# A change to a kernel

A Trainium2 kernel in Tile. Each change is traced through the code before it is run; then its result is given, and at the end why.

## The inputs

From the reference program:

~~~python
D_MODEL = 1024
BATCH = 1
SEQ = 256
DEPTH = 1
HEAD_DIM = 64
N_HEADS_A = D_MODEL // (2 * HEAD_DIM)
N_HEADS_B = D_MODEL // (2 * HEAD_DIM)
WIDTH_A = N_HEADS_A * HEAD_DIM
WIDTH_B = N_HEADS_B * HEAD_DIM
MIX_WIDTH = WIDTH_A + WIDTH_B
N_IDX_HEADS = 8
IDX_DIM = 64
TOPK_MAX = 256
D_FF = 2816
N_BUCKETS = 32
MAX_DISTANCE = 128
SPARSE_BLOCK = 32
SB_BLOCK = 128
N_SUBLAYERS = 3
N_MOD = 3 * N_SUBLAYERS
EPS = 1e-6
IN_SIZES = [WIDTH_A, WIDTH_A, WIDTH_A, N_IDX_HEADS * IDX_DIM, IDX_DIM, N_IDX_HEADS,
            WIDTH_B, WIDTH_B, WIDTH_B]
IN_COLS = sum(IN_SIZES)
IN_SPLITS = list(np.cumsum(IN_SIZES)[:-1])
DEPTH_2 = 2
N_A = DEPTH_2 // 2
N_B = DEPTH_2 - N_A
DIFF_HEADS = 8
DIFF_HEAD_DIM = 64
DIFF_V_DIM = 2 * DIFF_HEAD_DIM
DIFF_QK_WIDTH = DIFF_HEADS * 2 * DIFF_HEAD_DIM
DIFF_V_WIDTH = DIFF_HEADS * DIFF_V_DIM
MLA_HEADS = 8
MLA_NOPE = 128
MLA_ROPE = 64
MLA_V = 128
Q_LORA = 384
KV_LORA = 256
D_FF_2 = 4 * D_MODEL
ROPE_THETA = 10000.0
SUBLN_EPS = 1e-5
def setup_inputs(seed=0):
    out = dict(first_inputs(seed))
    for name, value in second_inputs(seed + 1).items():
        if name != "x":
            out[name + "_2"] = value
    return out
def setup_inputs(seed=0):
    import zlib
    import numpy as np
    out = dict(_drawn_inputs(seed))
    spreads = {}
    factors = {'g_out_b': 3.159,
     'attn_norm_g_2': 3.169,
     'lambda_q2_2': 8.0,
     'lambda_k2_2': 6.884,
     'subln_g_2': 4.569,
     'kv_in_norm_g_2': 8.0,
     'kv_norm_g_2': 8.0,
     'q_norm_g_2': 8.0,
     'mlp_norm_g_2': 2.743,
     'final_norm_g_2': 7.879,
     'lambda_q1_2': 6.194,
     'lambda_k1_2': 3.055}
    for name, (base, spread) in spreads.items():
        noise = np.random.default_rng([zlib.crc32(name.encode()), seed]).standard_normal(out[name].shape)
        drawn = base * np.exp(spread * noise) if base else spread * noise
        out[name] = __import__('jax').numpy.asarray(drawn.astype(out[name].dtype))
    for name, factor in factors.items():
        out[name] = (out[name] * factor).astype(out[name].dtype)
    return out
~~~

## The kernel

This version passes the check below. Parts that the changes do not touch are left out, as marked.

~~~python
import math
from contextlib import ExitStack
import numpy as np
import concourse.bass as bass
import concourse.tile as tile
from concourse import mybir
from concourse._compat import with_exitstack
F32 = mybir.dt.float32
F32R = mybir.dt.float32r
BF16 = mybir.dt.bfloat16
AF = mybir.ActivationFunctionType
ALU = mybir.AluOpType
PSUM = bass.MemoryType.PSUM
DRAM = bass.MemoryType.DRAM
P = 128
S = 256
D = 1024
KD = D // P
NFF = 2816 // P
NFF2 = 4096 // P
NEG = -1.0e30
TAKEN = -3.0e38
TOPK = 64
EPS = 1e-6
SUBLN_EPS = 1e-5
LAMBDA_INIT = 0.8 - 0.6 * math.exp(-0.0)
WI_SCALE = 512.0 ** -0.5
MLA_SCALE = 192.0 ** -0.5
BIASW = 384
NR = 7
NW = 7
NW2 = 5
NW3 = 4
AHEAD = NR - 2
RAWC = 1024
GRP = 6
GRPO = 3
MF = 3
RATE = (0.5, 1.0, 1.0, 0.5)
YS = 2
TR = 2
MIXA = (10, 20, 20)
LOS = {("dqk", 1, 0): "pool", ("woa", 6): "dve", ("wdkv", 0): "pool"}
LASTA = 256
NW1 = 4
# ... lines 46 to 52 stand in the diff
MG = 1
NF = 4
NRAW = 7
M0 = 7
SPARE = (3, 3)
MSP = (2, 0)
MLE = 1
TQ = 1
YM = 2
C_C = 0
C_GPRE = 8
C_GOUTA = 32
C_GOUTB = 36
C_ATT = 40
C_MLP = 56
C_KVIN = 72
C_KV = 80
C_QN = 82
C_SUB = 85
C_KIDX = 86
C_BADA = 87
NCOLS = 160
K_ID = 0
K_CM = 128
K_L = 256
K_ROPE = 384
NKEPT = 640
K_SM = 640
NCONST = 768
def ffn_seq(M, start, grp, lead=0):
    ops, d = [], 0
    for m in range(start, M):
        ops.append(("up", m))
        for _ in range(0 if m < lead - 1 else 2 if m > start or not start else 0):
# ... lines 87 to 93 left out
def plan():
# ... lines 95 to 125 left out
    for a, b in (("qa", "ka"), ("qb", "kb")):
# ... lines 127 to 172 left out
def pack_stream(a):
# ... lines 174 to 178 left out
    o_qa, o_ka, o_va, o_qi, o_ki, _, o_qb, o_kb, o_vb = offs[:9]
    def ktiles(w):
        return w.reshape(w.shape[0] // P, P, w.shape[1]).transpose(1, 0, 2)
    def piece(key):
# ... lines 183 to 186 left out
        elif n == "f2":
            r = slice(256 * key[1], 256 * key[1] + 256)
# ... lines 189 to 199 left out
        elif n == "kiva":
            r = slice(P * key[1], P * key[1] + P)
            w = np.concatenate([w_in[r, o_ki:o_ki + 72], w_in[r, o_va:o_va + 512]], axis=1)
        elif n in ("qi", "qa", "ka", "qb", "kb"):
            o = {"qi": o_qi, "qa": o_qa, "ka": o_ka, "qb": o_qb, "kb": o_kb}[n] + P * key[1]
# ... lines 205 to 249 left out
def pack_cols(a):
# ... lines 251 to 254 left out
    for o, v in ((C_C, a["c"]), (C_GPRE, a["g_pre"]), (C_GOUTA, a["g_out_a"]), (C_GOUTB, a["g_out_b"]),
# ... lines 256 to 261 left out
def pack_const():
# ... lines 263 to 272 left out
    for t in range(2):
        r = slice(P * t, P * t + P)
# ... lines 275 to 284 left out
def model_kernel(ctx, tc, x, stream, cols, const, rows, relb, onehot, out):
    nc = tc.nc
    act, dve, pool, pe = nc.scalar, nc.vector, nc.gpsimd, nc.tensor
    cp = ctx.enter_context(tc.tile_pool(name="cp", bufs=1))
    rawp = ctx.enter_context(tc.tile_pool(name="rawp", bufs=NRAW))
    whp = ctx.enter_context(tc.tile_pool(name="whp", bufs=NR))
    wlp = ctx.enter_context(tc.tile_pool(name="wlp", bufs=NR))
    bigp = ctx.enter_context(tc.tile_pool(name="bigp", bufs=6))
    wk = ctx.enter_context(tc.tile_pool(name="wk", bufs=2))
    sm = ctx.enter_context(tc.tile_pool(name="sm", bufs=24))
    dp = ctx.enter_context(tc.tile_pool(name="dp", bufs=1, space=DRAM))
    accp = ctx.enter_context(tc.tile_pool(name="accp", bufs=4, space=PSUM))
    mmp = ctx.enter_context(tc.tile_pool(name="mmp", bufs=4, space=PSUM))
    ctx.enter_context(tc.manual_schedule())
    def big(dt, name):
        return bigp.tile([P, 8, S], dt, tag="big", name=name)
    def w1k(name):
        return wk.tile([P, D], F32, tag="w1k", name=name, bufs=NW1)
    def w512(name):
        return wk.tile([P, 512], F32, tag="w512", name=name, bufs=NW)
    def w256(name):
        return wk.tile([P, S], F32, tag="w256", name=name, bufs=NW2)
    def w128(name):
        return wk.tile([P, P], F32, tag="w128", name=name, bufs=NW3)
    def f_tiles(F, m, M):
        if M - GRP <= m < M - GRP + 2:
            if m == M - GRP:
                F["x"] = wk.tile([P, D], F32R, tag="w1k", name="fx", bufs=NW1)
            c = 512 * (m - M + GRP)
            F[m] = F["x"][:, c:c + S], F["x"][:, c + S:c + 2 * S]
        else:
            F[m] = (wk.tile([P, S], F32R, tag="fh", name="fh", bufs=NF),
                    wk.tile([P, S], F32R, tag="fl", name="fl", bufs=NF))
    def junk(n):
        return wk.tile([P, 512], BF16, tag="junk", name="junk", bufs=1)[:, 0:n]
# ... lines 320 to 323 left out
    def bank():
        return mmp.tile([P, 512], F32, tag="mm", name="mm")
    def new_n():
        return big(F32R, "nh"), big(F32R, "nl")
    def new_acc():
        return [[abank() for _ in range(2)] for _ in range(2)]
    def tk(t):
        return slice(t * P, (t + 1) * P)
    cl = cp.tile([P, NCOLS], F32, name="cl")
    nc.sync.dma_start(cl, cols)
    h = [cp.tile([P, D], F32, name=f"h{t}") for t in range(2)]
    for i in range(2):
        nc.sync.dma_start(h[0][:, 512 * i:512 * i + 512], x[tk(0), 512 * i:512 * i + 512])
# ... lines 337 to 352 left out
    cb = cp.tile([P, D], F32, name="cb")
# ... lines 354 to 360 left out
    items, _ = stream_offsets()
    st = {"i": 0, "l": 0, "w": 0, "rel": 0, "lo": "dve", "ahead": AHEAD}
    tiles = {}
    ada_acc = {}
    bg = []
    def load(key, n, off):
        raw = w1k("raw0") if key[0] == "ada" and key[1] < 2 else rawp.tile([P, RAWC], F32, tag="raw", name="raw")
        nc.sync.dma_start(raw[:, 0:n], stream[off:off + P * n].rearrange("(p w) -> p w", p=P))
        return raw[:, 0:n]
    def ada_item(key, raw):
        _, j, k = key
        i = j // 3
        if j % 3 < 2:
            dst, init, scale = (ac_b, cl[:, C_BADA + 8 * j + k:C_BADA + 8 * j + k + 1], 1.0) if j % 3 == 0 else \
                (ac_a, bpg[:, 8 * i + k:8 * i + k + 1], cl[:, C_GPRE + 8 * i + k:C_GPRE + 8 * i + k + 1])
            dve.tensor_tensor_reduce(out=raw, in0=raw, in1=cb, scale=scale, scalar=init, op0=ALU.mult, op1=ALU.add,
                                     accum_out=dst[:, i, k:k + 1])
        else:
            if k == 0:
                ada_acc[j] = w1k("ada")
# ... lines 381 to 384 left out
            dve.scalar_tensor_tensor(a, raw, sc[:, k:k + 1], a, op0=ALU.mult, op1=ALU.add)
            if k == 7:
                bg.append(ada_gate(j, a))
# ... lines 388 to 394 left out
        key, n, _ = items[st["i"]]
# ... lines 396 to 416 left out
        tiles[key] = (wh, wl)
# ... lines 418 to 428 left out
        for _ in range(n):
# ... lines 430 to 435 left out
    pending = []
    urgent = []
    def tick(rate=2):
        for g in [g for g in reversed(bg) if g in urgent] + [g for g in bg if g not in urgent]:
            if next(g, StopIteration) is StopIteration:
                bg.remove(g)
        while pending and rate and pending[0][0]():
            g = pending.pop(0)[1]
            next(g)
            bg.append(g)
            rate -= 1
        pump()
    def begin(g):
        if next(g, StopIteration) is not StopIteration:
            bg.append(g)
# ... lines 451 to 453 left out
    def mm(o, l, r, start=False):
        pe.matmul(o, l, r, start=start, stop=True, skip_group_check=True)
    def mode_a(o, w, c0, n, k, first):
        (wh, wl), (nh, nl) = w, n
        mm(o, wh[:, c0:c0 + P], nh[:, k, :], start=first)
        mm(o, wh[:, c0:c0 + P], nl[:, k, :])
        mm(o, wl[:, c0:c0 + P], nh[:, k, :])
    def mode_b(os, xh, xl, w, c0, N, first):
        wh, wl = w
        for j, o in enumerate(os):
            mm(o, xh, wh[:, c0 + j * N:c0 + j * N + N], start=first)
        for j, o in enumerate(os):
            mm(o, xh, wl[:, c0 + j * N:c0 + j * N + N])
        for j, o in enumerate(os):
            mm(o, xl, wh[:, c0 + j * N:c0 + j * N + N])
    def down(acc, x_, w, first):
        for t in range(2):
            mode_b(acc[t], x_[0][:, tk(t)], x_[1][:, tk(t)], w, 0, 512, first)
    class Tail:
        def __init__(self, acc, ws, xs, nspare=0, upfront=NR):
            self.acc, self.ws, self.xs, self.gone = acc, ws, xs, {}
            spare.extend(big(F32R, "spare") for _ in range(nspare))
            pump_n(upfront)
        def one(self, j, t, nn, part=slice(0, 512), own=None):
            x_, (wh, wl) = self.xs[j], self.ws[j]
            c = slice(512 * nn + part.start, 512 * nn + part.stop)
            o = (self.acc[t][nn] if own is None else own)[:, part]
            mm(o, x_[0][:, tk(t)], wh[:, c], start=own is not None and j == 0)
            mm(o, x_[0][:, tk(t)], wl[:, c])
            mm(o, x_[1][:, tk(t)], wh[:, c])
# ... lines 484 to 517 left out
    def transposes(src, n):
        tp = bank()
# ... lines 520 to 522 left out
    def gsplit(dh, dl, tp, g):
        act.activation(dh, tp, AF.Copy, scale=g)
        dve.scalar_tensor_tensor(dl, tp, g, dh.bitcast(F32), op0=ALU.mult, op1=ALU.subtract)
    def gsplits(dh, dl, tp, gcol):
        nb = dh.shape[1]
        for j in range(nb):
            act.activation(dh[:, j, :], tp[:, j * P:(j + 1) * P], AF.Copy, scale=cl[:, gcol + j:gcol + j + 1])
        for j in range(nb):
            dve.scalar_tensor_tensor(dl[:, j, :], tp[:, j * P:(j + 1) * P], cl[:, gcol + j:gcol + j + 1],
                                     dh[:, j, :].bitcast(F32), op0=ALU.mult, op1=ALU.subtract)
    def mod(i, k, y2, tp, on_act):
# ... lines 534 to 536 left out
        else:
            dve.tensor_scalar(y2, tp, a, b, op0=ALU.mult, op1=ALU.add)
    def evac_gain(n, t, hf, tp, gcol):
        gsplits(n[0][:, 4 * hf:4 * hf + 4, tk(t)], n[1][:, 4 * hf:4 * hf + 4, tk(t)], tp, gcol + 4 * hf)
    class Post:
# ... lines 542 to 544 left out
        def sq(self, nn):
            square_sum(self.acc[nn], D, self.ss[:, nn:nn + 1])
        def u_(self, nn):
            self.u[nn] = w512("u")
            dve.tensor_tensor(self.u[nn], self.acc[nn], self.G[:, nn * 512:(nn + 1) * 512], op=ALU.mult)
# ... lines 550 to 554 left out
        def c(self, nn):
            hs = half(self.t, nn)
            dve.scalar_tensor_tensor(hs, self.u[nn], self.r, hs, op0=ALU.mult, op1=ALU.add)
    class Pre1:
# ... lines 559 to 561 left out
        def stat(self, hf):
            square_sum(half(self.t, hf), D, self.ss[:, hf:hf + 1])
        def r_(self):
            self.r = inv_rms(self.ss)
        def yy(self, hf, on_act):
# ... lines 567 to 569 left out
            else:
                dve.tensor_scalar(self.y[hf], half(self.t, hf), self.r, None, op0=ALU.mult)
        def T(self, hf):
            self.tp[hf] = transposes(self.y[hf], 4)
        def y2_(self, a, b, on_act=False, psum=False):
            y = (bank() if psum else w512("y2"))[:, 0:(b - a) * P].rearrange("p (a b) -> p a b", b=P)
# ... lines 576 to 579 left out
        def hi(self, k):
            act.activation(self.n[0][:, k:k + 2, tk(self.t)], self.y2[k], AF.Copy)
        def lo(self, k):
            dve.tensor_tensor(self.n[1][:, k:k + 2, tk(self.t)], self.y2[k],
                              self.n[0][:, k:k + 2, tk(self.t)].bitcast(F32), op=ALU.subtract)
# ... lines 585 to 651 left out
    def enter_block2(tail, add, pres, first, stats=None, early=0, each=(0, 0, 0)):
# ... lines 653 to 658 left out
        def stat(t, hf):
            if stats is not None:
                square_sum(half(t, hf), D, stats[:, 2 * t + hf:2 * t + hf + 1])
# ... lines 662 to 693 left out
        last = (bank(), bank()) if pres[1:] else (abank(), abank())
        for i in range(2):
            for j in range(2):
                c = slice((2 * i + j) * P, (2 * i + j + 1) * P)
                pe.transpose(last[i][:, j * P:(j + 1) * P], half(1, 1)[:, c], ident)
        def e11(pre):
            for n_, g in pre:
                for i in range(2):
                    k = slice(4 + 2 * i, 6 + 2 * i)
                    gsplits(n_[0][:, k, tk(1)], n_[1][:, k, tk(1)], last[i], g + 4 + 2 * i)
# ... lines 704 to 707 left out
    def enter_diff(tail, add, n, g, first, aside):
        def T(t):
            return [transposes(half(t, hf), 4) for hf in range(2)]
        def E(t, tps):
            for hf in range(2):
                evac_gain(n, t, hf, tps[hf], g)
        tail.go(0, 0)
        add(0, 0)
        tail.go(0, 1)
        add(0, 1)
        aside(0)
        m = len(tail.ws) - 2
        tail.t1(0, m)
        tps = T(0)
        tail.t1(m)
        E(0, tps)
        add(1, 0)
        add(1, 1)
        first[0]()
        tps = T(1)
        first[1]()
        E(1, tps)
        aside(1)
    sc = cp.tile([P, 8], F32, name="sc")
    act.activation(sc, cl[:, C_C:C_C + 8], AF.Silu)
    ac_a = cp.tile([P, 3, 8], F32, name="ac_a")
    ac_b = cp.tile([P, 3, 8], F32, name="ac_b")
    bpg = cp.tile([P, 24], F32, name="bpg")
    G = {}
    def ada_gate(j, a):
        i = j // 3
        gp = w1k("gp")
# ... lines 740 to 746 stand in the diff
            yield
        g = wk.tile([P, D], F32, tag="G", name="G", bufs=1)
        for n in range(2):
            c = slice(n * 512, (n + 1) * 512)
            ps = bank()
            if j in GSP:
                mm(ps, onesr, ah[:, c], start=True)
                mm(ps, onesr, al[:, c])
            else:
                mm(ps, ones, a[:, c], start=True)
            dve.scalar_tensor_tensor(g[:, c], ps, 1.0 if i == 1 else 0.5, gp[:, c], op0=ALU.mult, op1=ALU.mult)
        G[i] = g
    def swiglu(ps, fh, fl):
        sg = w256("sg")
        act.activation(sg, ps[:, 0:S], AF.Silu)
        dve.tensor_tensor(sg, sg, ps[:, S:2 * S], op=ALU.mult)
        def split():
            act.activation(fh, sg, AF.Copy)
            dve.tensor_tensor(fl, sg, fh.bitcast(F32), op=ALU.subtract)
        return split
    class Ffn2:
        def __init__(self, n):
            self.n, self.ps, self.F, self.sg = n, [None, None], {}, [None, None]
        def mul(self, t, qs):
            if self.ps[t] is None:
                self.ps[t] = abank()
            for q in qs:
                proj_b(self.ps, ("f2",), self.n, q, 512, 2, (t,))
                if t:
                    st["rel"] += 1
                if t and q < 3:
                    tick()
        def act(self, t):
# ... lines 780 to 782 left out
            dve.tensor_tensor(sg, sg, ps[:, S:2 * S], op=ALU.mult)
        def out(self, t):
# ... lines 785 to 789 left out
            for m in range(2):
                act.activation(F[m][0][:, tk(t)], tp[:, m * P:(m + 1) * P], AF.Copy)
            for m in range(2):
                dve.tensor_tensor(F[m][1][:, tk(t)], tp[:, m * P:(m + 1) * P], F[m][0][:, tk(t)].bitcast(F32),
                                  op=ALU.subtract)
    def ffn_steps(f, n, start, F, acc, ps0=None):
        for op, m in ffn_seq(NFF, start, GRP):
            if op == "up":
                ps = ps0 if m == start and ps0 is not None else bank()
# ... lines 799 to 817 left out
    def start_ffn():
        n = new_n()
        yT = big(F32, "yT")
        dve.scalar_tensor_tensor(bpg.rearrange("p (a b) -> p a b", b=8),
                                 cl[:, C_BADA:C_BADA + 72].rearrange("p (a b) -> p a b", b=24)[:, :, 8:16], 1.0,
                                 cl[:, C_GPRE:C_GPRE + 24].rearrange("p (a b) -> p a b", b=8), op0=ALU.add, op1=ALU.mult)
        cps = [bank() for _ in range(2)]
        for k in range(8):
            mm(cps[k // 4][:, k % 4 * P:k % 4 * P + P], cl[:, C_C + k:C_C + k + 1].broadcast_to([P, P]), ident,
               start=(k % 4 == 0))
        raws.append(load(*items[0]))
        for i in range(2):
            nc.sync.dma_start(h[1][:, 512 * i:512 * i + 512], x[tk(1), 512 * i:512 * i + 512])
# ... lines 831 to 836 left out
        for hf in range(2):
            square_sum(half(0, hf), D, ss[0][:, hf:hf + 1])
# ... lines 839 to 841 left out
        for hf in range(2):
            dve.tensor_scalar(ys[0][hf], half(0, hf), r0, None, op0=ALU.mult)
        for hf in range(2):
            dve.tensor_tensor_reduce(out=ys[1][hf], in0=half(1, hf), in1=half(1, hf), scale=1.0 / D, scalar=0.0,
                                     op0=ALU.mult, op1=ALU.add, accum_out=ss[1][:, hf:hf + 1])
# ... lines 847 to 851 left out
        tps = [bank() for _ in range(4)]
# ... lines 853 to 865 left out
        def first(k, q):
# ... lines 867 to 871 left out
            for ps_, ms in groups:
                for i, (a, b) in enumerate(ps_):
                    for m in ms:
                        mm(acc[m][:, q * S:q * S + S], a[:, m * P:m * P + P], b[:, k, :],
# ... lines 876 to 884 left out
        acc = [abank() for _ in range(4)] + [bank() for _ in range(M0 - 4)]
# ... lines 886 to 903 left out
        Fh, Fl = big(F32R, "Fh"), big(F32R, "Fl")
        F = {m: (Fh[:, m, :], Fl[:, m, :]) for m in range(M0)}
        ps = bank()
# ... lines 907 to 915 left out
    def mlp(l, tail, add, next_rr):
        n = new_n()
        F = {}
        first_ps = [bank() for _ in range(0)]
# ... lines 920 to 922 left out
        def relu2(m, ps):
            f_tiles(F, m, NFF2)
            rl, ff = w256("rl"), w256("ff")
            act.activation(rl, ps[:, 0:S], AF.Relu)
            dve.tensor_tensor(ff, rl, rl, op=ALU.mult)
# ... lines 928 to 932 left out
        def chunk(m, ks):
            if m not in pb:
                pb[m] = bank()
# ... lines 936 to 949 left out
        for _ in range(MF):
# ... lines 951 to 953 left out
        for t in range(2):
            r = rms_of([half(t, 0), half(t, 1)], D)
            r2 = cp.tile([P, 1], F32, name=f"r2_{l}_{t}")
            dve.tensor_tensor(r2, r, r, op=ALU.mult)
            rr.append(r2)
        acc = new_acc()
        for op, m in ffn_seq(NFF2, 0, GRP, MF):
            if op == "up":
                if m < MF:
                    continue
                ps = bank()
# ... lines 965 to 976 left out
        def add_out(t, nn, part=slice(0, 512), own=None):
            hs = half(t, nn)[:, part]
            dve.scalar_tensor_tensor(hs, (acc[t][nn] if own is None else own)[:, part], rr[t], hs, op0=ALU.mult, op1=ALU.add)
        return tail, add_out
    def position_bias(biasT):
        for _ in range(12):
            yield
# ... lines 984 to 988 left out
        for i in (1, 2):
            pool.tensor_scalar(cmaskw[:, i * P:(i + 1) * P], cmask, -1.0, None, op0=ALU.mult)
        ps = bank()
        mm(ps[0:8, 0:BIASW], rb, oh, start=True)
# ... lines 993 to 996 left out
        for _ in range(6):
            yield
        wide = dp.tile([P, 8 * BIASW], F32, name="wide")
        nc.scalar.dma_start(wide, scr.rearrange("h u -> (h u)").unsqueeze(0).broadcast_to([P, 8 * BIASW]))
        for _ in range(2):
            yield
        nc.scalar.dma_start(biasT, bass.AP(wide.tensor, wide.offset + P - 1, [[8 * BIASW - 1, P], [BIASW, 8], [1, S]]))
    def proj_b(ps, name, n, q, N, per, ts, rel=True):
        w = weights(*name, q)
        for t in ts:
            for kk in range(per):
                k = per * q + kk
                mode_b([ps[t][:, 0:N]], n[0][:, k, tk(t)], n[1][:, k, tk(t)], w, N * kk, N, k == 0)
    def half_rows(pss, f, start):
        for t, c0, W in BLK:
            for j in range(2):
                mm(pss[j][:, c0:c0 + W], *f(slice(64 * j, 64 * j + 64), t, W), start=start and t == 1)
    BLK = ((1, 0, S), (0, S, P))
    def mixers(tail, acc0, biasT):
# ... lines 1016 to 1018 left out
        def kiva(k, t):
# ... lines 1020 to 1022 left out
            mode_b([A[t][:, 0:292], B[t][:, 0:292]], nh[:, k, tk(t)], nl[:, k, tk(t)], w, 0, 292, k == 0)
# ... lines 1024 to 1030 left out
            kiva(k, 1)
            if k < 7:
                st["rel"] += 1
                pump(3)
        st["ahead"] = 3
        va = w1k("va").rearrange("p (a b) -> p a b", a=2)
        flags = {}
        kiT = cp.tile([P, S], F32, name="kiT")
        wis = [cp.tile([P, 8], F32, name=f"wi{t}") for t in range(2)]
        def keys():
            kd = []
            rs = [rms_of([A[t][:, 0:64]], 64) for t in range(2)]
            for t in range(2):
                dve.tensor_scalar(wis[t], A[t][:, 64:72], WI_SCALE, None, op0=ALU.mult)
                act.activation(va[:, t, 0:220], A[t][:, 72:292], AF.Copy)
                kt = w128("kt")
                for j in range(2):
                    dve.tensor_scalar(kt[:, 64 * j:64 * j + 64], A[t][:, 0:64], rs[t], None, op0=ALU.mult)
                kd.append(kt)
            for t in range(2):
                act.activation(va[:, t, 220:512], B[t][:, 0:292], AF.Copy)
            yield
            tp = bank()
            for t in range(2):
                pe.transpose(tp[:, tk(t)], kd[t], ident)
            act.activation(kiT, tp[:, 0:S], AF.Copy, scale=cl[:, C_KIDX:C_KIDX + 1])
        begin(keys())
        st["rel"] += 1
        pump()
        qiT = w1k("qiT").rearrange("p (a b) -> p a b", a=4)
        z = [w256("z0"), w256("z1")]
        dve.memset(z[1][:, 0:P], 0.0)
        dve.tensor_copy(z[0][:, 0:P], cmask)
# ... lines 1064 to 1081 stand in the diff
        def topk():
            st["lo"] = "pool"
            for i in range(TOPK // 8):
                m8 = [small(8) for _ in range(2)]
                for t in (1, 0):
                    W = P * (t + 1)
                    dve.max(m8[t], z[t][:, 0:W])
                for t in (1, 0):
                    W = P * (t + 1)
                    dve.match_replace(out=z[t][:, 0:W], in_to_replace=m8[t], in_values=z[t][:, 0:W], imm_value=TAKEN)
                if i % TR == TR - 1:
                    yield
            st["lo"] = "dve"
            yield
            for t in (1, 0):
                W = P * (t + 1)
                sel = w256("sel")
                dve.tensor_scalar(sel[:, 0:W], z[t][:, 0:W], TAKEN, NEG, op0=ALU.not_equal, op1=ALU.mult)
                if t == 1:
                    dve.tensor_copy(selb[t][:, 0:P], sel[:, 0:P])
                dve.tensor_tensor(selb[t][:, W - P:W], sel[:, W - P:W], cmask, op=ALU.add)
            for _ in range(YS):
                yield
            flags["sel"] = True
        for m in range(4):
            ps = abank() if m else bank()
            w = weights("qi", m)
            for k in range(8):
# ... lines 1110 to 1116 stand in the diff
            rs = [rms_of(parts[t], 512) for t in range(2)]
            ys = []
            for t in range(2):
                y = w512("yo")
                c = 0
                for p_ in parts[t]:
                    dve.tensor_scalar(y[:, c:c + p_.shape[-1]], p_, rs[t], None, op0=ALU.mult)
                    c += p_.shape[-1]
# ... lines 1125 to 1130 stand in the diff
        def dsa_pair(m):
            qk = flags["qa", m]
            rsum = small(4)
            es = []
            pss = [abank() for _ in range(2)]
            for j in range(2):
                for t, c0, W in BLK:
                    mm(pss[j][:, c0:c0 + W], identb, selb[t][:, 0:W], start=(t == 1))
            half_rows(pss, lambda pr, t, W: (qk[pr, 0, tk(t)], qk[pr, 1, 0:W]), False)
            for j in range(2):
                hd = 2 * m + j
                ps = pss[j]
                s = w512("s")
                mx, nm = small(2), small(2)
                for t, c0, W in BLK:
                    c = slice(c0, c0 + W)
                    dve.tensor_tensor_reduce(out=s[:, c], in0=ps[:, c], in1=biasT[:, hd, S - W:S], scale=1.0,
                                             scalar=-3.0e38, op0=ALU.add, op1=ALU.max, accum_out=mx[:, t:t + 1])
                dve.tensor_scalar(nm, mx, -1.0, None, op0=ALU.mult)
                for t, c0, W in BLK:
                    c = slice(c0, c0 + W)
# ... lines 1152 to 1158 stand in the diff
                pT = w512("pT")
                act.activation(pT[:, 0:3 * P], tp[:, 0:3 * P], AF.Copy)
                pTs.append(pT)
            yield
            op = bank()
            for j in range(2):
                hd = 2 * m + j
                for i, (t, b) in enumerate(((1, 0), (1, 1), (0, 0))):
                    mm(op[:, (2 * t + j) * 64:(2 * t + j) * 64 + 64], pTs[j][:, i * P:(i + 1) * P],
                       va[:, b, hd * 64:hd * 64 + 64], start=(j == 0 and i == 0))
            rs = small(4)
            dve.reciprocal(rs, rsum)
            for t in range(2):
                dve.tensor_tensor(oa[:, t * 512 + m * P:t * 512 + m * P + P].rearrange("p (a b) -> p a b", a=2),
                                  op[:, tk(t)].rearrange("p (a b) -> p a b", a=2),
                                  rs[:, 2 * t:2 * t + 2].unsqueeze(2).broadcast_to([P, 2, 64]), op=ALU.mult)
            n_done["a"] += 1
            if n_done["a"] == 4:
                flags["da"] = big(F32R, "da")
                bg.append(mix_out([[oa[:, 0:512]], [oa[:, 512:1024]]], C_GOUTA, flags["da"]))
        aTs = {}
        def sb_pair(m):
            qk = flags["qb", m]
            zs = [bank() for _ in range(2)]
            for ps in zs:
                mm(ps[:, 0:P], identb, smaskb, start=True)
                mm(ps[:, S:S + P], identb, smaskb)
            for a, b in ((0, S), (P, S)):
                for j, ps in enumerate(zs):
                    pr = slice(64 * j, 64 * j + 64)
                    mm(ps[:, 2 * a:2 * a + b - a], qk[pr, 1, a:a + P], qk[pr, 0, a:b])
            sps = []
            for j in range(2):
                na, sp = w512("na")[:, 0:3 * P], w512("sp")
                act.activation(na, zs[j][:, 0:3 * P], AF.Abs)
                act.activation(na, na, AF.Exp, scale=-1.0)
                act.activation(na, na, AF.Ln, bias=1.0)
                dve.scalar_tensor_tensor(sp[:, 0:3 * P], zs[j][:, 0:3 * P], 0.0, na, op0=ALU.max, op1=ALU.add)
                sps.append(sp)
            yield
            for j in range(2):
                ps, sp, hd = zs[j], sps[j], 2 * m + j
                mm(ps[:, 0:S], lneg, sp[:, 0:S])
                mm(ps[:, P:S], nones, sp[:, S:S + P])
                mm(ps[:, S:S + P], lneg, sp[:, S:S + P])
                if hd % 4 == 0:
                    aTs["t"] = big(F32, "aTs").rearrange("p a b -> p (a b)")
                aT = aTs["t"][:, (hd % 4) * 3 * P:(hd % 4) * 3 * P + 3 * P]
                act.activation(aT, ps[:, 0:3 * P], AF.Exp)
                aTs[hd] = aT
        def qk_proj(a, b, m):
            ps = abank()
            qk = w512("qk").rearrange("p (a b) -> p a b", a=2)
            for j, name in enumerate((a, b)):
                w = weights(name, m)
                for k in range(8):
                    mode_a(ps[:, j * S:(j + 1) * S], w, k * P, n, k, k == 0 and j == 0)
                if j:
                    act.activation(qk[:, 0, :], ps[:, 0:S], AF.Copy, scale=0.125)
                    act.activation(qk[:, 1, :], ps[:, S:2 * S], AF.Copy)
                    flags[a, m] = qk
                done(1)
# ... lines 1221 to 1227 stand in the diff
            qk_proj("qb", "kb", m)
        vb = w1k("vb").rearrange("p (a b) -> p a b", a=2)
        ps = [abank() for _ in range(2)]
        for q in range(4):
            proj_b(ps, ("vb",), n, q, 512, 2, (0, 1))
            if q == 3:
                for t in range(2):
                    act.activation(vb[:, t, :], ps[t], AF.Copy)
            done()
        acc = new_acc()
        st["ahead"] = AHEAD
        while C_GOUTA not in flags:
            tick()
        da = flags["da"]
        db = big(F32R, "db")
        xs = [(d[:, k, :], d[:, 4 + k, :]) for d in (da, db) for k in range(4)]
        for k in range(2):
            down(acc, xs[k], weights("wout", k), k == 0)
            done()
            if k == 0:
                while 7 not in aTs:
                    tick()
                ops = [bank() for _ in range(2)]
                for hd in range(8):
                    o, aT = ops[hd // 4], aTs[hd]
                    c = slice(hd * 64, hd * 64 + 64)
                    b = hd % 4 * 64
                    mm(o[:, b:b + 64], aT[:, 0:P], vb[:, 0, c], start=(hd % 4 == 0))
                    mm(o[:, S + b:S + b + 64], aT[:, P:S], vb[:, 0, c])
                    mm(o[:, S + b:S + b + 64], aT[:, S:S + P], vb[:, 1, c])
                g = mix_out([[ops[0][:, t * S:(t + 1) * S], ops[1][:, t * S:(t + 1) * S]] for t in range(2)], C_GOUTB, db)
                next(g)
        next(g, None)
        st["lo"] = "dve"
        return Tail(acc, [weights("wout", k) for k in range(2, 8)], xs[2:], 2), acc
    def rope_tabs(t, r, name):
        cs = cp.tile([P, 2, 64], F32, name=name)
        dve.tensor_scalar(cs.rearrange("p a b -> p (a b)"), kc[:, K_ROPE + P * t:K_ROPE + P * t + P], r, None,
                          op0=ALU.mult)
# ... lines 1267 to 1269 left out
    def rope(o, ps, nh_, cs, room=None):
        t1, t2 = room or (w512("t1"), w512("t2"))
        t1, t2 = (x_[:, 0:64 * nh_].rearrange("p (a b) -> p a b", b=64) for x_ in (t1, t2))
        src = ps.rearrange("p (a b) -> p a b", b=64)
        dve.tensor_tensor(t1, src, cs[:, 0:1, :].broadcast_to([P, nh_, 64]), op=ALU.mult)
        for a, b in ((0, 32), (32, 0)):
            dve.tensor_tensor(t2[:, :, a:a + 32], src[:, :, b:b + 32], cs[:, 1:2, a:a + 32].broadcast_to([P, nh_, 32]),
                              op=ALU.mult)
        ROPE_E.tensor_tensor(o.rearrange("p (a b) -> p a b", b=64), t1, t2, op=ALU.add)
    def softmax_bank(s, ps, su, o=None):
        mn = small(2)
        for t, c0, W in BLK:
            dve.tensor_tensor_reduce(out=s[:, c0:c0 + W], in0=ps[:, c0:c0 + W], in1=cmaskw[:, c0:c0 + W], scale=1.0,
                                     scalar=3.0e38, op0=ALU.add, op1=ALU.min, accum_out=mn[:, t:t + 1])
        for t, c0, W in BLK:
            act.activation((s if o is None else o)[:, c0:c0 + W], s[:, c0:c0 + W], AF.Exp, bias=mn[:, t:t + 1],
# ... lines 1286 to 1288 left out
    def lambdas():
        dve.tensor_scalar(gsub, cl[:, C_SUB:C_SUB + 1], (1.0 - LAMBDA_INIT) * math.sqrt(128.0), None, op0=ALU.mult)
        jk = w128("ljk")[:, 0:64]
        d, e = small(2), small(2)
        for i in range(2):
            dve.tensor_tensor_reduce(out=jk, in0=lamin[:, 128 * i:128 * i + 64], in1=lamin[:, 128 * i + 64:128 * i + 128],
                                     scale=1.0, scalar=0.0, op0=ALU.mult, op1=ALU.add, accum_out=d[:, i:i + 1])
        act.activation(e, d, AF.Exp)
        dve.scalar_tensor_tensor(nlam, e[:, 1:2], -LAMBDA_INIT, e[:, 0:1], op0=ALU.add, op1=ALU.subtract)
    def diff_attention(tail, add):
# ... lines 1299 to 1307 left out
        def aside(t):
# ... lines 1309 to 1312 left out
            r = rms_of([half(t, 0), half(t, 1)], D)
# ... lines 1314 to 1319 left out
        flags = {}
        QKs = {}
        oT = []
        tmp = big(F32, "ropes").rearrange("p (a c) b -> p a (c b)", c=2)
        def qk_finish(j, ps):
            QK = w1k("QK").rearrange("p (a b) -> p a b", a=4)
# ... lines 1326 to 1330 left out
            yield
            yield
            for t in range(2):
                tp = transposes(ros[t], 4).rearrange("p (a b) -> p a b", a=4)
                act.activation(QK[:, 0:2, tk(t)], tp[:, 0:2, :], AF.Copy, scale=-0.125)
                act.activation(QK[:, 2:4, tk(t)], tp[:, 2:4, :], AF.Copy)
            yield
            QKs[j] = QK
        def head(hd):
            QK, c = QKs[hd // 2], hd % 2
            su = small(4)
            e = []
            pss = [bank() for _ in range(2)]
            half_rows(pss, lambda pr, t, W: (QK[pr, c, tk(t)], QK[pr, 2 + c, 0:W]), True)
            for j in range(2):
                s = w512("s")
                softmax_bank(s, pss[j], [su[:, 2 * j + t:2 * j + t + 1] for t in range(2)], pss[j] if j else None)
                e.append(pss[j] if j else s)
            for _ in range(YH[0]):
                yield
            inv, cf = small(4), small(2)
            dve.reciprocal(inv, su)
            for t in range(2):
                dve.tensor_scalar(cf[:, t:t + 1], su[:, t:t + 1], nlam, inv[:, 2 + t:3 + t], op0=ALU.mult, op1=ALU.mult)
            for t, c0, W in BLK:
                cc = slice(c0, c0 + W)
                dve.scalar_tensor_tensor(e[0][:, cc], e[1][:, cc], cf[:, t:t + 1], e[0][:, cc], op0=ALU.mult, op1=ALU.add)
            for _ in range(YH[1]):
                yield
# ... lines 1360 to 1362 left out
            for _ in range(YH[2]):
                yield
            while ("v", hd // 4) not in flags:
                yield
            op = bank()
            ec = slice(hd * P, (hd + 1) * P)
            mm(op[:, 0:P], aT[:, S:S + P], v[:, 0, ec], start=True)
            mm(op[:, P:S], aT[:, 0:P], v[:, 0, ec])
            mm(op[:, P:S], aT[:, P:S], v[:, 1, ec])
            ss, va_, r = small(2), small(2), small(2)
            for t in range(2):
                square_sum(op[:, tk(t)], 128, ss[:, t:t + 1], scale=inv[:, t:t + 1])
            EPE.tensor_scalar(va_, ss, 128.0 * SUBLN_EPS, None, op0=ALU.add)
            rsqrt(r, va_)
            for _ in range(YH[4]):
                yield
            ys = []
            for t in range(2):
                y = w128("yd")
                dve.tensor_scalar(y, op[:, tk(t)], r[:, t:t + 1], inv[:, t:t + 1], op0=ALU.mult, op1=ALU.mult)
                ys.append(y)
            for _ in range(YH[3]):
                yield
            tp = bank()
            for t in range(2):
                pe.transpose(tp[:, tk(t)], ys[t], ident)
            gsplit(oT[0][:, hd, :], oT[1][:, hd, :], tp[:, 0:S], gsub)
            flags["o", hd] = True
        for hd in range(8):
            urgent.append(head_lazy(head, hd))
            pending.append((lambda hd=hd: hd // 2 in QKs, urgent[-1]))
        for q in range(4):
            proj_b(ps0, ("dqk", 0), n, q, 512, 2, (1,))
            if q == 3:
                bg.append(qk_finish(0, ps0))
            done(1)
        oT.extend(new_n())
        v = big(F32, "v10").rearrange("p (t a) b -> p t (a b)", t=2)
        for part in ("v0", "qk1", "qk2", "qk3", "v1"):
            j = int(part[-1])
            ps = [abank() for _ in range(2)]
            for q in range(4):
                proj_b(ps, ("d" + part[:-1], j), n, q, 512, 2, (0, 1))
                if q == 3:
                    if part[0] == "v":
                        for t in range(2):
                            act.activation(v[:, t, 512 * j:512 * j + 512], ps[t], AF.Copy, scale=rk[t])
                        flags["v", j] = True
                    else:
                        bg.append(qk_finish(j, ps))
                done(1)
        return attention_out("woa", oT, flags)
    def head_lazy(f, hd):
        g = f(hd)
        yield from g
    def attention_out(name, oT, flags):
        acc = new_acc()
        xs = [(oT[0][:, k, :], oT[1][:, k, :]) for k in range(8)]
        for k in range(8 - GRPO):
            while ("o", k) not in flags:
# ... lines 1423 to 1425 left out
        while ("o", 6) not in flags:
            tick(1)
        tail = Tail(acc, [weights(name, k) for k in range(8 - GRPO, 8)], xs[8 - GRPO:], 0, 0)
        for t in range(2):
            if ("o", 7) not in flags:
                tail.go(t, 0, 0, GRPO - 1)
                tick(1)
        while ("o", 7) not in flags:
# ... lines 1434 to 1438 left out
    def latent_attention(tail, add):
# ... lines 1440 to 1446 left out
        def kv_rest():
# ... lines 1448 to 1454 left out
            dve.tensor_scalar(ev, vh, EPS, None, op0=ALU.mult)
# ... lines 1456 to 1461 left out
        flags = {}
        krT = cp.tile([P, S], F32, name="krT")
        def lora(ps, nb, gcol, name, extra=None):
            d = big(F32R, name)
# ... lines 1466 to 1470 left out
            for t in range(2):
                c = w512("c")[:, 0:nb * P]
                dve.tensor_scalar(c, ps[t][:, 0:nb * P], r[:, t:t + 1], None, op0=ALU.mult)
# ... lines 1474 to 1476 left out
            for _ in range(3 if extra else 2):
                yield
            for t in range(2):
                tp = transposes(cs[t], nb)
                gsplits(d[:, 0:nb, tk(t)], d[:, 4:4 + nb, tk(t)], tp, gcol)
            flags[name] = (d[:, 0:nb, :], d[:, 4:4 + nb, :])
            if extra:
                yield
# ... lines 1485 to 1493 left out
        def kr_b():
            tp = bank()
            for t in range(2):
                pe.transpose(tp[:, tk(t)], krs[t], ident)
            act.activation(krT, tp[:, 0:S], AF.Copy)
        for q in range(4):
            if q > 2:
                kv_down((q,))
            if q == 3:
                bg.append(lora(kps, 2, C_KV, "ckv", (kr_a, kr_b)))
# ... lines 1504 to 1506 left out
        for q in range(4):
            proj_b(qps, ("wdq",), n1, q, 384, 2, (0, 1))
            if q == 3:
                bg.append(lora(qps, 3, C_QN, "cq"))
            done()
        while "ckv" not in flags:
            tick()
        ckv = flags["ckv"]
        v = big(F32, "v10").rearrange("p (t a) b -> p t (a b)", t=2)
        vps = [[abank(), abank()], [bank(), bank()]]
# ... lines 1517 to 1523 left out
        knT = big(F32, "knT")
        def k_nope(q):
            w = weights("ukn", q)
            for i in range(2):
# ... lines 1528 to 1531 left out
                hd = 4 * q + 2 * i
                act.activation(knT[:, hd:hd + 2, :], ps.rearrange("p (a b) -> p a b", a=2), AF.Copy)
            flags["kn", q] = True
            done(1)
        k_nope(0)
        while "cq" not in flags:
            tick(1)
        cq = flags["cq"]
        qrT = w1k("qrT").rearrange("p (a b) -> p a b", a=4)
        qnT = big(F32, "qnT")
        ps = [abank() for _ in range(2)]
        tq = [kc[:, K_ROPE + P * t:K_ROPE + P * t + P].rearrange("p (a b) -> p a b", a=2) for t in range(2)]
        def q_rope():
# ... lines 1545 to 1549 left out
            yield
            yield
            for t in range(2):
                tp = transposes(ros[t], 4)
                act.activation(qrT[:, :, tk(t)], tp.rearrange("p (a b) -> p a b", a=4), AF.Copy, scale=-MLA_SCALE)
            flags["qr"] = True
        for i in range(2):
            w = weights("uqr", i)
            for k in ((0, 1), (2,))[i]:
                for t in range(2):
                    mode_b([ps[t]], cq[0][:, k, tk(t)], cq[1][:, k, tk(t)], w, 512 * (k % 2), 512, k == 0)
            if i == 1:
                bg.append(q_rope())
            done(1)
        oT = new_n()
        def pair(m):
            su = small(4)
            lgs = [bank() for _ in range(2)]
            for j in range(2):
                for t, c0, W in BLK:
                    mm(lgs[j][:, c0:c0 + W], qnT[:, 2 * m + j, tk(t)], knT[:, 2 * m + j, 0:W], start=(t == 1))
            half_rows(lgs, lambda pr, t, W: (qrT[pr, m, tk(t)], krT[pr, 0:W]), False)
# ... lines 1572 to 1577 left out
            for j in range(2):
                dve.reciprocal(rs[:, 2 * j:2 * j + 2], su[:, 2 * j:2 * j + 2])
                for t, c0, W in BLK:
                    c = slice(c0, c0 + W)
                    dve.tensor_scalar(es[j][:, c], es[j][:, c], rs[:, 2 * j + t:2 * j + t + 1], None, op0=ALU.mult)
            for _ in range(YM):
                yield
            aTs = []
            for j in range(2):
                tp = bank()
# ... lines 1588 to 1592 left out
            yield
            op = bank()
            for j, aT in enumerate(aTs):
                ec = slice((2 * m + j) * P, (2 * m + j + 1) * P)
                mm(op[:, j * S:(j + 1) * S], v[:, 0, ec], aT[:, 0:S], start=(j == 0))
                mm(op[:, j * S + P:(j + 1) * S], v[:, 1, ec], aT[:, S:S + P])
# ... lines 1599 to 1601 left out
            for j in range(2):
                flags["o", 2 * m + j] = True
        for m in range(4):
            pending.append((lambda m=m: "qr" in flags and ("qn", m) in flags and ("kn", m // 2) in flags,
                            head_lazy(pair, m)))
        def q_nope(q):
# ... lines 1608 to 1613 left out
            flags["qn", q] = True
# ... lines 1615 to 1620 left out
        return attention_out("wob", oT, flags)
    n, F, ps = start_ffn()
    biasT = big(F32, "biasT")
    bg.append(position_bias(biasT))
# ... lines 1625 to 1636 left out
    def f2_out():
        yield
        yield
# ... lines 1640 to 1650 left out
    tail, add = diff_attention(tail, add_post)
    tail, add = mlp(0, tail, add, None)
    tail, add = latent_attention(tail, add)
    tail, add = mlp(1, tail, add, None)
    fg = w1k("fg")
    nc.gpsimd.dma_start(fg, rows[:, 3072:4096].broadcast_to([P, 1024]))
    ss = small(2)
    ahead = slice(0, LASTA)
    add(1, 1, ahead)
    for nn in range(2):
        tail.go(0, nn)
        add(0, nn)
        square_sum(half(0, nn), D, ss[:, nn:nn + 1])
    r = inv_rms(ss)
    for nn in range(2):
        o = w512("fo")
        c = slice(nn * 512, (nn + 1) * 512)
        dve.scalar_tensor_tensor(o, half(0, nn), r, fg[:, c], op0=ALU.mult, op1=ALU.mult)
        nc.sync.dma_start(out[tk(0), c], o)
    ss = small(3)
    hg = [w512("hg") for _ in range(2)]
    own = bank()
    for i, (nn, part) in enumerate(((0, slice(0, 512)), (1, ahead), (1, slice(LASTA, 512)))):
        c = slice(512 * nn + part.start, 512 * nn + part.stop)
# ... lines 1675 to 1682 left out
        square_sum(h[1][:, c], D, ss[:, i:i + 1])
        (pool if i < 2 else dve).tensor_tensor(hg[nn][:, part], h[1][:, c], fg[:, c], op=ALU.mult)
# ... lines 1685 to 1692 left out
    nc.scalar.dma_start(out[tk(1), 0:512], o[0])
    dve.tensor_scalar(o[1], hg[1], r, None, op0=ALU.mult)
    nc.sync.dma_start(out[tk(1), 512:1024], o[1])
def kernel(**inputs):
# ... lines 1697 to 1702 left out
    arrays = {
        "in_x_dram": np.ascontiguousarray(a["x"].reshape(S, D)),
# ... lines 1705 to 1713 left out
    args.append(nc.dram_tensor("out_0_dram", (S, D), F32, kind="ExternalOutput").ap())
# ... lines 1715 to 1717 left out
    return r.results[0]["out_0_dram"].reshape(1, S, D)
~~~

## The check

Each version is built for the chip and then run in the instruction-level simulator with its race detector on. The run must end, and the outputs must be finite and agree with the reference within bounds. A version can fail by a data race, a semaphore race, a deadlock, NaN or inf, wrong values, a read of memory that it has not written, or a refusal by the build. The simulator fills memory that was never written with NaN and refuses most reads of bytes that still belong to an earlier tile. Tile gives a tile its slot at its first write; tiles of one tag take their slots in the order in which the code first writes them, while other ready work may be reordered; a deadlock over slots is found when the kernel is built.

## Change 1, to the kernel above

~~~diff
--- before.py
+++ after.py
@@ -46,7 +46,7 @@
 EL1 = ((1, 2), 1)
 EL2 = ((0, 1), 0)
 G4 = 7
-GSP = {2: 1, 8: 1}
+GSP = {2: 1, 5: 1, 8: 1}
 LO0 = "pool"
 YH = (1, 1, 1, 1, 1)
 EACH = (1, 1, 1)
@@ -740,7 +740,11 @@
         nc.sync.dma_start(gp, rows[:, 1024 * i:1024 * i + 1024].broadcast_to([P, 1024]))
         if j in GSP:
             yield
-            ah, al = (wk.tile([P, D], F32R, tag="w1k", name=x_, bufs=NW1) for x_ in ("ah", "al"))
+            if j == 5:
+                ab = big(F32R, "ab").rearrange("p a b -> p (a b)")
+                ah, al = ab[:, 0:D], ab[:, D:2 * D]
+            else:
+                ah, al = (wk.tile([P, D], F32R, tag="w1k", name=x_, bufs=NW1) for x_ in ("ah", "al"))
             act.activation(ah, a, AF.Copy)
             (pool if GSP[j] else dve).tensor_tensor(al, a, ah.bitcast(F32), op=ALU.subtract)
         for _ in range(4):
@@ -1064,18 +1068,26 @@
         dve.tensor_copy(z[1][:, P:S], cmask)
         selb = [cp.tile([P, S], BF16, name=f"selb{t}") for t in range(2)]
         def scores(m):
+            b1, b0 = [bank() for _ in range(2)], bank()
+            for i in range(2):
+                for j in range(2):
+                    pr = slice(64 * j, 64 * j + 64)
+                    mm(b1[i][:, j * S:(j + 1) * S], qiT[pr, m + i, tk(1)], kiT[pr, 0:S], start=(j == 0))
+            for i in range(2):
+                for j in range(2):
+                    pr = slice(64 * j, 64 * j + 64)
+                    c = (2 * i + j) * P
+                    mm(b0[:, c:c + P], qiT[pr, m + i, tk(0)], kiT[pr, 0:P], start=(i == 0 and j == 0))
             rls = []
-            pss = [bank() for _ in range(2)]
-            half_rows(pss, lambda pr, t, W: (qiT[pr, m, tk(t)], kiT[pr, 0:W]), True)
-            for j in range(2):
+            for ps in (*b1, b0):
                 rl = w512("rl")
-                act.activation(rl[:, 0:3 * P], pss[j][:, 0:3 * P], AF.Relu)
+                act.activation(rl, ps, AF.Relu)
                 rls.append(rl)
-            for j in range(2):
-                for t, c0, W in BLK:
-                    dve.scalar_tensor_tensor(z[t][:, 0:W], rls[j][:, c0:c0 + W], wis[t][:, 2 * m + j:2 * m + j + 1],
-                                             z[t][:, 0:W], op0=ALU.mult, op1=ALU.add)
-            if m == 3:
+            for i in range(4):
+                hd = 2 * m + i
+                for t, rl, W in ((1, rls[i // 2][:, i % 2 * S:i % 2 * S + S], S), (0, rls[2][:, i * P:(i + 1) * P], P)):
+                    dve.scalar_tensor_tensor(z[t][:, 0:W], rl, wis[t][:, hd:hd + 1], z[t][:, 0:W], op0=ALU.mult, op1=ALU.add)
+            if m == 2:
                 bg.append(topk())
             return
             yield
@@ -1110,7 +1122,8 @@
                 mode_a(ps[:, 0:S], w, k * P, n, k, k == 0)
             act.activation(qiT[:, m, :], ps[:, 0:S], AF.Copy)
             done()
-            bg.append(scores(m))
+            if m % 2:
+                bg.append(scores(m - 1))
         oa = w1k("oa")
         n_done = {"a": 0}
         def mix_out(parts, gcol, d):
@@ -1125,6 +1138,8 @@
                 ys.append(y)
             yield
             for t in range(2):
+                if t and gcol == C_GOUTA:
+                    yield
                 tp = transposes(ys[t], 4)
                 gsplits(d[:, 0:4, tk(t)], d[:, 4:8, tk(t)], tp, gcol)
             flags[gcol] = True
@@ -1152,7 +1167,8 @@
                     act.activation(s[:, c], s[:, c], AF.Exp, bias=nm[:, t:t + 1],
                                    accum_out=rsum[:, 2 * t + j:2 * t + j + 1])
                 es.append(s)
-            yield
+            for _ in range(1 if m else 2):
+                yield
             pTs = []
             for j in range(2):
                 tp = transposes(es[j], 3)
@@ -1221,7 +1237,8 @@
         for m in range(4):
             pending.append((lambda m=m: flags.get("sel") and ("qa", m) in flags, dsa_pair(m)))
         for m in range(4):
-            pending.append((lambda m=m: ("qb", m) in flags, sb_pair(m)))
+            urgent.append(sb_pair(m))
+            pending.append((lambda m=m: ("qb", m) in flags and n_done["a"] == 4, urgent[-1]))
         for m in range(4):
             qk_proj("qa", "ka", m)
         for m in range(4):
~~~

### Trace

1. Hunks in order.
- `GSP` gains key 5: `ada_gate(5, a)` takes the split path.
- `ada_gate`: for `j == 5`, `ah`/`al` are halves of one new `big` tile `ab` (tag `big`, 6 slots).
- `scores(m)`: handles two `qiT` columns per call; three `mm` banks (`b1[0]`, `b1[1]`, `b0`) instead of two, three `w512` tiles, new matmul layout, `half_rows` removed, `topk` at `m == 2`.
- `qi` loop: `scores(m - 1)` appended for odd `m` only.
- `mix_out`: one more `yield` before `t == 1` for `C_GOUTA`.
- `dsa_pair`: two yields for `m == 0`.
- `sb_pair`: made urgent, gated on `n_done["a"] == 4`.

2. `ab` shapes. `big` is `[P, 8, 256]`, flattened to 2048 columns; `ah = ab[:, 0:1024]`, `al = ab[:, 1024:2048]`. `act.activation(ah, a, AF.Copy)` writes `ah`; `pool.tensor_tensor(al, a, ah.bitcast(F32), ...)` writes `al`, with all operands in SBUF, which GpSimd can reach. Both writes precede `mm(ps, onesr, ah[:, c], start=True)` and `mm(ps, onesr, al[:, c])`, with `c` = 0:512 and 512:1024. Coverage is complete. Does tag `big` overflow? `biasT`, `nh` and `nl` are live in the mixers. The point in the stream where `("ada", 5, 7)` arrives lies in `plan()`, which is left out, so the count cannot be formed.

3. `scores` inputs. Calls are `scores(0)` after `m = 1` and `scores(2)` after `m = 3`. `scores(0)` reads `qiT[pr, 0..1, ...]`, written by `act.activation(qiT[:, m, :], ...)` for `m = 0, 1` before the append. `scores(2)` reads columns 2 and 3, likewise written. `kiT` is written in the second step of `keys()`, which sits earlier in `bg`; the first `scores` now starts later than before. No unwritten input.

4. `scores` indices. `b1[i]`: `j = 0` fills columns 0:256, `j = 1` 256:512, so `Relu` over the whole bank reads only written words. `b0`: `c` = 0, 128, 256, 384, which covers 0:512. Head at `(i, j)` is `2(m + i) + j = 2m + (2i + j)`. The vector loop uses `hd = 2m + i'` with `rls[i' // 2]` at `i' % 2 * S` and `rls[2]` at `i' * P`, the same numbering. For `m = 0`, `hd` = 0..3; for `m = 2`, `hd` = 4..7; `wis[t]` has 8 columns. `topk` is appended after the last update of `z`. The arithmetic matches the old version.

5. Written-bits. `start=(j == 0)` clears the bits of `b1[i]`; the `j = 1` matmul finds clear bits in 256:512 and overwrites. `b0` has `start` on its first matmul only, with disjoint columns after it. The Trainium skill, PSUM page, gives this as a working idiom: first flag on the first matmul in the bank, later groups on disjoint columns. All outputs span 128 partitions. Closed.

6. What did `half_rows` protect? The removed code ran `mm(pss[j][:, c0:c0 + W], ...)` with `slice(64 * j, 64 * j + 64)`: operands from partitions 0:64 wrote `pss[0]`, operands from 64:128 wrote `pss[1]`. Each 64-row tile of the array had its own bank. `sb_pair` keeps the same pairing with `zs[j]` and `pr`.

7. New pairing, run by hand for `m = 0`:
- mm 1: `qiT[0:64, 0, 128:256]`, `kiT[0:64, 0:256]` into `b1[0][:, 0:256]`, row tile 0.
- mm 2: `qiT[64:128, 0, 128:256]`, `kiT[64:128, 0:256]` into `b1[0][:, 256:512]`, row tile 64.
- mm 3, 4: the same two row tiles into `b1[1]`.
- mm 5 to 8: row tiles 0, 64, 0, 64, all into `b0`.
The row tile follows the operands' start partition, so neighbours on TensorE alternate between row tiles while writing one bank over all four quadrants.

8. Is that ordered? The Trainium skill, PSUM page, states that different row tiles may not access one bank at the same time, that software must synchronise them, and that two TensorE writes from different row tiles of one tiling mode into one bank and quadrant raise the collision error at four or more fp32 columns; here the widths are 256 and 128. The Trainium skill, TensorE page, states that matmuls start and end in program order but that those in distinct row groups run concurrently, a few nanoseconds apart. Program order therefore leaves mm 1 and mm 2 overlapping. No instruction or wait stands between them in the printed code, and Tile gives two TensorE instructions queue order only. The overlap is present in `scores(0)` and again in `scores(2)`, on every schedule: a PSUM bank conflict.

9. Slots in `scores`. The body takes three of four `mm` slots in one generator step, and each bank is released by its `Relu`. A bank held elsewhere across a yield leaves three free. `w512` has `NW = 7`; three `rl` are released by the vector loop in the same step. No cycle shows in the printed lines.

10. `sb_pair` gate. `n_done["a"]` reaches 4 after the four `dsa_pair` entries, which stand ahead in `pending`, so the queue drains. `while C_GOUTA not in flags: tick()` and `while 7 not in aTs: tick()` keep ticking. `w512` count once the gate opens: at most three `qb` `qk` tiles are live. `mix_out` joins `bg` during the loop, where the list was already formed, so its first step comes a tick later. In the tick of `n_done == 4`, `sb_pair(0)` and `sb_pair(1)` may both pop (`rate=2`): four `sp` plus a passing `na` on top of `qk` tile 2, and all four `mm` banks held over a yield. Whether `qb` 1 is flagged by then, and with which `rate`, depends on `done()`, which is left out. A slot deadlock is possible there and cannot be shown.

11. Urgent order. `reversed(bg)` runs a later `sb_pair` first. If pairs 0 and 1 pop together, pair 1 (`hd` = 2, 3) runs before `hd % 4 == 0` sets `aTs["t"]`, a missing key at build time. This depends on the same unseen timing of `("qb", m)` flags, so it stays a possibility only.

12. Extra yields. In `mix_out` the `yo` tile for `t = 1` lives one tick longer and `flags[gcol]` is still set after both halves. The `C_GOUTB` call has no new yield, so `next(g)` and `next(g, None)` still complete it. In `dsa_pair(0)` two `s` tiles live one tick longer; data order is unchanged.

13. Weighing. The build comes first, and steps 2, 10 and 11 leave a slot cycle or build error open, but each rests on omitted lines. The row-tile conflict of steps 7 and 8 follows from printed lines alone and occurs on every schedule, first at the `j = 1` matmul into `b1[0]` in `scores(0)`. The forecast is a PSUM bank conflict reported as a data race, with a build-time deadlock a distant second.

Verdict before the run: it fails with a data race (chance of passing: 10 in 100).

### Result

The version failed with a data race.

~~~text
PsumBankConflict: PSUM bank conflict (core 0): PE WRITE(mm_2714) and the earlier PE WRITE(mm_2714) both use PSUM bank 5, partitions 0-31, and nothing orders them: the earlier instruction is PE instruction #1536 and engine PE is only synchronized with PE instructions through #1487. PSUM collision: two Tensor Engine matmuls from different row tiles (stationary operands at SBUF partitions 0 and 64, tiling mode 64x128) write the same PSUM bank quadrant (partitions 0-127 and 0-127) without ordering. The PE array runs different row tiles of one tiling mode concurrently; on trn2 this is NRT error 1004 (PSUM_COLLISION) at 4 or more fp32 columns per matmul and silently wrong sums at 1-2 columns.
Prior Instruction I-2717 :  PE Matmult wait:S[Activation_49]>=199 out=[dt.float32@mm_2714_set:[[512, 128], [1, 256]]] in=[dt.float32@kiT_2559_set:[[256, 64], [1, 256]], dt.float32@qiT_2606_set+128:[[1024, 64], [1, 128]]] start_tensor_calc=True stop_tensor_calc=True tile_size=(64, 128) tile_position=(0, 0) 
Current Instruction I-2718 :  PE Matmult out=[dt.float32@mm_2714_set+256:[[512, 128], [1, 256]]] in=[dt.float32@kiT_2559_set+16384:[[256, 64], [1, 256]], dt.float32@qiT_2606_set+65664:[[1024, 64], [1, 128]]] start_tensor_calc=False stop_tensor_calc=True tile_size=(64, 128) tile_position=(64, 0)  update:S[PE_49]+=2
~~~

## Trying a fix

Steps 7 and 8 found this: I-2717 and I-2718 are the first two `scores(0)` matmuls, row tiles 0 and 64 into `mm_2714`, bank 5, unordered. The shared `b0` repeats the slip. Each row tile needs its own bank, at both widths, within four `mm` slots.

~~~diff
--- before.py
+++ after.py
@@ -1069,22 +1069,17 @@
         selb = [cp.tile([P, S], BF16, name=f"selb{t}") for t in range(2)]
         def scores(m):
-            b1, b0 = [bank() for _ in range(2)], bank()
-            for i in range(2):
-                for j in range(2):
-                    pr = slice(64 * j, 64 * j + 64)
-                    mm(b1[i][:, j * S:(j + 1) * S], qiT[pr, m + i, tk(1)], kiT[pr, 0:S], start=(j == 0))
-            for i in range(2):
-                for j in range(2):
-                    pr = slice(64 * j, 64 * j + 64)
-                    c = (2 * i + j) * P
-                    mm(b0[:, c:c + P], qiT[pr, m + i, tk(0)], kiT[pr, 0:P], start=(i == 0 and j == 0))
-            rls = []
-            for ps in (*b1, b0):
-                rl = w512("rl")
-                act.activation(rl, ps, AF.Relu)
-                rls.append(rl)
+            rls = [w512("rl") for _ in range(3)]
+            for t, W in ((1, S), (0, P)):
+                pss = [bank() for _ in range(2)]
+                for i in range(2):
+                    for j, ps in enumerate(pss):
+                        pr = slice(64 * j, 64 * j + 64)
+                        mm(ps[:, i * W:(i + 1) * W], qiT[pr, m + i, tk(t)], kiT[pr, 0:W], start=(i == 0))
+                for j, ps in enumerate(pss):
+                    act.activation(rls[j] if t else rls[2][:, j * S:(j + 1) * S], ps[:, 0:2 * W], AF.Relu)
             for i in range(4):
                 hd = 2 * m + i
-                for t, rl, W in ((1, rls[i // 2][:, i % 2 * S:i % 2 * S + S], S), (0, rls[2][:, i * P:(i + 1) * P], P)):
+                c = i % 2 * S + i // 2 * P
+                for t, rl, W in ((1, rls[i % 2][:, i // 2 * S:i // 2 * S + S], S), (0, rls[2][:, c:c + P], P)):
                     dve.scalar_tensor_tensor(z[t][:, 0:W], rl, wis[t][:, hd:hd + 1], z[t][:, 0:W], op0=ALU.mult, op1=ALU.add)
             if m == 2:
~~~

Each bank now receives one row tile only, and any slot reuse waits for the `Relu` that read it. Both `Relu` calls of a pair precede the next pair, so two free `mm` slots suffice. Three `rl` tiles remain, each fully written, and the head indices follow the new layout. The risk left is an older one: `ab` in the `big` slots, or `sb_pair` order and slots once its gate opens. Both rest on omitted lines and weigh less than the cure. Chance of passing: 78 in 100.

The patched version passed the check.

The run confirms the cure: the race is gone, on `b0`'s columns too, and the values agree; the patched version was not run on a chip. Two `qiT` columns (four heads) per call and all other hunks stay. Given up is the packing into three banks and three `Relu` calls: there are now four of each, in two pairs, and the second pair may wait for a slot. The printed lines show no further place to mend.

## Why change 1 failed

The rule that decides the case is the PSUM page's, cited in step 8: different row tiles of one tiling mode run concurrently and may not write one bank at the same time, so software must order them. Disjoint columns do not help. Before the change `half_rows` protected these lines, since it wrote `pss[j]` from `slice(64 * j, 64 * j + 64)`.

A chip would be harmed: the message gives the collision error, and these matmuls are wide enough for it.

The trace in hindsight. The forecast was right, and steps 6 to 8 decided it. Steps 2, 10 and 11 rested on left-out lines (`plan()`, `done()`) and left their doubts open. The passing run settles them for this schedule: the patched version keeps those hunks, and it was built and ran, so there was no slot deadlock over `big`, `w512` or `mm` and no missing `aTs["t"]`. The failing version, too, got through the build, which settles step 9's slot count. The conflicts on `b1[1]` and `b0` were not reached, and the patched version does not have them.

To carry over. When a change repacks matmul outputs into fewer PSUM banks, list each matmul's operand start partition beside its bank. Matmuls from different row tiles of one tiling mode (here partitions 0 and 64) whose outputs share a 32-partition quadrant need separate banks or an explicit order, even when their columns are disjoint and the start flags are right.
